# A change to a kernel

A Trainium2 kernel in raw Bass for eight cores. Each change is traced through the code before it is run; then its result is given, and at the end why.

## The inputs

From the reference program:

~~~python
D_MODEL = 1024
BATCH = 4
SEQ = 4096
DEPTH = 1
GRID_W = 64
HEAD_DIM = 64
N_NA_HEADS = D_MODEL // 128
NA_WIDTH = N_NA_HEADS * HEAD_DIM
WIN_H = 8
WIN_W = 16
N_FOURIER_GROUPS = 4
FOURIER_WIDTH = D_MODEL // 2
FOURIER_GROUP_DIM = FOURIER_WIDTH // N_FOURIER_GROUPS
IN_WIDTH = 3 * NA_WIDTH + FOURIER_WIDTH + 2 * D_MODEL
D_FF = 4 * D_MODEL
N_MOD = 6
EPS = 1e-6
def setup_inputs(seed: int = 0) -> dict:
    key = jax.random.key(seed)
    ks = jax.random.split(key, 18)
    f32 = jnp.float32
    def nrm(k, shape, fan_in):
        return jax.random.normal(k, shape, f32) * (fan_in ** -0.5)
    L = DEPTH
    return {
        "x": jax.random.normal(ks[0], (BATCH, SEQ, D_MODEL), f32),
        "c": jax.random.normal(ks[1], (BATCH, D_MODEL), f32),
        "norm1_w": 1.0 + 0.05 * jax.random.normal(ks[2], (L, D_MODEL), f32),
        "norm2_w": 1.0 + 0.05 * jax.random.normal(ks[3], (L, D_MODEL), f32),
        "w_ada": nrm(ks[4], (L, D_MODEL, N_MOD * D_MODEL), D_MODEL) * 0.5,
        "b_ada": 0.02 * jax.random.normal(ks[5], (L, N_MOD * D_MODEL), f32),
        "w_in": nrm(ks[6], (L, D_MODEL, IN_WIDTH), D_MODEL),
        "b_in": 0.02 * jax.random.normal(ks[7], (L, IN_WIDTH), f32),
        "q_norm_w": 1.0 + 0.05 * jax.random.normal(ks[8], (L, HEAD_DIM), f32),
        "k_norm_w": 1.0 + 0.05 * jax.random.normal(ks[9], (L, HEAD_DIM), f32),
        "rpb": 0.1 * jax.random.normal(ks[10], (L, N_NA_HEADS, 2 * WIN_H - 1, 2 * WIN_W - 1), f32),
        "w_na_out": nrm(ks[11], (L, NA_WIDTH, D_MODEL), NA_WIDTH),
        "w_fn_out": nrm(ks[12], (L, FOURIER_WIDTH, D_MODEL), FOURIER_WIDTH),
        "b_fn_out": 0.02 * jax.random.normal(ks[13], (L, D_MODEL), f32),
        "w_o": nrm(ks[14], (L, D_MODEL, D_MODEL), D_MODEL),
        "w_mlp_in": nrm(ks[15], (L, D_MODEL, D_FF), D_MODEL),
        "w_mlp_out": nrm(ks[16], (L, D_FF, D_MODEL), D_FF),
    }
~~~

## The kernel

This version passes the check below. Parts that the changes do not touch are left out, as marked.

~~~python
import contextlib
import numpy as np
import ml_dtypes
import concourse.bass as bass
import concourse.mybir as mybir
from concourse.bass_utils import run_bass_kernel_spmd
F32 = mybir.dt.float32
BF16 = mybir.dt.bfloat16
AF = mybir.ActivationFunctionType
ALU = mybir.AluOpType
AX = mybir.AxisListType
EPS = 1e-6
KB = 1024
ARENA_BYTES = 206 * KB
NEG = -30000.0
# ... lines 16 to 21 stand in the diff
    last = ["q0", "k0", "v0", "q1", "k1", "v1", "q2", "k2", "m0", "q3", "k3", "v2", "K0", "K1", "V0", "K2", "K3", "m1",
            "V1", "v3"]
    groups = [["q0", "q1", "q2", "k0", "q3", "k1", "v0", "k2", "v1", "k3", "v2", "v3"],
              [kind + str(idx) for kind, idx in fold], [kind + str(idx) for kind, idx in qkv], last]
    order = [(g, name) for g, names in enumerate(groups) for name in names]
    base = [[g for g, _ in order].index(i) for i in range(4)]
    inject = {}
    def put(i, *what):
        inject.setdefault(i, []).append(what)
    for g, pairs in enumerate([((0, 2), (4, 3)), ((0, 4), (9, 5)), ((0, 6), (4, 7)), ((0, 8), (7, 9), (13, 10))]):
# ... lines 32 to 44 left out
    for p in range(len(order) + LAG):
        steps += inject.get(p, [])
        if p < len(order):
# ... lines 48 to 50 left out
            steps.append(("P", p, kind, idx, o, j if kind in "qk" else -1, o not in seen))
            seen.add(o)
# ... lines 53 to 55 left out
        if p - LAG in pend:
            steps.append(("Q", pend.pop(p - LAG)))
    return steps
def filler():
    fill = [[] for _ in range(129)]
    fill[0].append(("T", 0, 0))
    fill[1].append(("T", 0, 1))
    for M in range(8):
        b = 2 + 11 * M
        if M < 6:
            fill[b + 1].append(("S", 22 + 2 * M))
            fill[b + 4].append(("S", 23 + 2 * M))
            fill[b + 6].append(("L", 11 + M))
            fill[b + 7].append(("D", 11 + M))
        for t, h, at in ((0, 0, 1), (0, 1, 3), (1, 0, 7), (1, 1, 9)):
            fill[b + at].append(("V", M, t, h, 0))
            fill[b + at + 1].append(("V", M, t, h, 1))
        for t, e, at in ((0, 0, 6), (0, 1, 7), (1, 0, 11), (1, 1, 12)):
            fill[b + at].insert(0, ("X", M, t, e))
        if M < 7:
# ... lines 76 to 86 stand in the diff
    def din(name, shape, dt=F32):
        return nc.dram_tensor(name, list(shape), dt, kind="ExternalInput").ap()
    x_d = din("x", [4096, 1024])
    smalls_d = din("smalls", [128, 115])
    cst_d = din("cst", [128, 896], BF16)
    wada_d = din("w_ada", [1024, 6144])
    bada_d = din("b_ada", [1, 6144])
# ... lines 94 to 100 stand in the diff
    wo_d = din("w_o", [1024, 1024])
    w1_d = din("w1", [1024, 4096])
# ... lines 103 to 108 stand in the diff
    wna_v = wna_d.rearrange("(a p) n -> p a n", p=128)
    wfna_v = wfna_d.rearrange("(a p) n -> p a n", p=128)
    wfnb_v = wfnb_d.rearrange("(a p) n -> p a n", p=128)
    wo_v = wo_d.rearrange("(kc p) n -> p kc n", p=128)
# ... lines 113 to 118 left out
    QK = [s for s in PROJ if s[5] >= 0]
    NQ = len(QK)
    KJ = [s[5] for s in QK if s[2] == "k"]
    NK = len(KJ)
    EVP = {s[1]: n + 1 for n, s in enumerate(s for s in PROJ if s[5] < 0)}
# ... lines 124 to 129 left out
    BEG, END, EVA, EVD = {}, {}, {}, {}
    def use_ends(key, by_act):
        END[key] = len(END) + 1
# ... lines 133 to 136 left out
    for it in range(129):
# ... lines 138 to 151 left out
    with es:
        arena = es.enter_context(nc.sbuf_tensor("arena", [128, ARENA_BYTES // 2], BF16))
        PS_all = es.enter_context(nc.psum_tensor("ps_all", [128, 4096], F32))
        def sem(name):
            return es.enter_context(nc.semaphore(name))
        def V(off, shape, dt):
            n = int(np.prod(shape[1:]))
            esz = 2 if dt == BF16 else 4
            off = int(off)
            assert off % 4 == 0 and off + n * esz <= ARENA_BYTES, (off, shape)
            v = arena[0:shape[0], off // 2:(off + n * esz) // 2]
            if dt == F32:
                v = v.bitcast(F32)
            if len(shape) == 3:
                v = v.rearrange("p (a b) -> p a b", a=shape[1])
            elif len(shape) == 4:
                v = v.rearrange("p (a b c) -> p a b c", a=shape[1], b=shape[2])
            return v
        def bank(k):
            return PS_all[:, k * 512:(k + 1) * 512]
        def pair(k):
            return PS_all[:, k * 1024:(k + 1) * 1024]
# ... lines 174 to 179 left out
        frow = [[cst[:, 384 + (2 * h + e) * 128:512 + (2 * h + e) * 128] for e in range(2)] for h in range(2)]
        smalls = V(1792, [128, 115], F32)
        c_sb, n1w, n2w, bada_pp = smalls[:, 0:8], smalls[:, 8:16], smalls[:, 16:24], smalls[:, 24:72]
        bin_pp, bfn_pp, qkw, svec = smalls[:, 72:104], smalls[:, 104:112], smalls[:, 112:114], smalls[:, 114:115]
# ... lines 184 to 195 left out
        brow = V(3 * KB, [128, 512], BF16)
# ... lines 197 to 200 left out
        hT_own = V(14 * KB, [128, 8, 2048], BF16)
        qT = V(46 * KB, [128, 4, 2048], BF16)
        kT = V(62 * KB, [128, 4, 2304], BF16)
# ... lines 204 to 219 left out
        att = [V(202 * KB + i * KB, [128, 8, 64], BF16) for i in range(2)]
        rec = [V(204 * KB + i * 32, [128, 8], F32) for i in range(2)]
        Ops = [bank(4)[:, 0:260].rearrange("p (a b) -> p a b", a=4),
               bank(5)[:, 0:260].rearrange("p (a b) -> p a b", a=4)]
# ... lines 224 to 238 stand in the diff
        t1 = [V((70 + i * 2) * KB, [128, 512], F32) for i in range(2)]
        t2 = [V((74 + i * 2) * KB, [128, 512], F32) for i in range(2)]
        stgo = [V((155 + i * 4) * KB, [128, 1024], F32) for i in range(2)]
        Wo = V(187 * KB, [128, 8, 1024], BF16)
# ... lines 243 to 252 left out
        s_cst, s_sm, s_gbc = sem("cst_in"), sem("smalls_in"), sem("gbc_in")
        s_wa, s_sc, s_rep = [sem(f"wada_in{i}") for i in range(4)], sem("silu"), sem("silu_rep")
        s_mod, s_m1, s_vk, s_ak = sem("mod1_mm"), sem("mod1_ready"), sem("dve_own"), sem("act_own")
        s_win = {k: sem(f"w{k}_in") for k in "qrkvw"}
        s_ss, s_lnx = sem("x_ss"), sem("x_ln")
        s_x, s_rst, s_xs = [sem(f"x_in{i}") for i in range(3)], sem("x_rstd"), sem("xs_ready")
# ... lines 259 to 270 stand in the diff
        s_xs2, s_tp2, s_h2 = sem("xs2_ready"), sem("tp2_done"), sem("h2T_ready")
        s_w1 = [sem("w1_in0"), sem("w1_in1")]
        s_st2, s_w2 = [sem("w2_in0"), sem("w2_in1")], sem("w2_ready")
        s_u, s_sqf, s_a, s_d, s_ac2, s_out = sem("up_mm"), sem("up_sq"), sem("up_act"), sem("down_mm"), sem("acc_add"), sem("out_done")
# ... lines 275 to 282 left out
        def spare(key):
            return bank(6 + BEG[key] % 2)
        def zcols(k1):
            return Zv[:, k1:k1 + 1] if k1 in (0, 32) else Zv[:, k1:65 - k1:64 - 2 * k1]
        def pe_program(e):
# ... lines 288 to 297 left out
            def transposes(q, half):
                b = 2 * q + half
                tp = bank_bf(b if b < 4 else 0)
                e.wait_ge(s_xs, 2 * q + 2)
# ... lines 302 to 322 left out
            for s in STEPS:
# ... lines 324 to 326 left out
                elif s[0] == "P":
# ... lines 328 to 330 left out
                    if p >= 6:
                        old = PROJ[p - 6]
                        if old[5] >= 0:
                            e.wait_ge(s_qk, old[5] + 1)
# ... lines 335 to 340 left out
                    out = bank(1 + p % 6)
                    hts = hT_own[:, :, o * 512:(o + 1) * 512] if o < 4 else hTh
                    n = 512 if o < 4 else 256
                    if kind in "qk":
                        for kc in range(8):
                            ins = e.matmul(out[:, 0:n], lhsT=Wqkv["qk".index(kind)][:, kc, idx * 128:(idx + 1) * 128],
# ... lines 347 to 359 left out
                    else:
                        e.wait_ge(s_wa2, 16 * (idx + 1))
                        ins = mod2(out, idx)
                    ins.then_inc(s_pj)
                elif s[0] == "Q":
                    j = s[1]
                    n = 512 if QK[j][4] < 4 else 256
                    e.wait_ge(s_sq, j + 1)
                    if j >= 1:
                        e.wait_ge(s_ln, j)
                    e.matmul(bank(7)[:, 0:n], lhsT=bones, rhs=sq[j % 3][:, 0:n], start=True,
# ... lines 371 to 383 stand in the diff
                e.wait_ge(s_fin, 2 * lp + 2)
                spare_free(e, key)
                tpa = spare(key).bitcast(BF16)
                attf = att[lp % 2].rearrange("p a b -> p (a b)")
                for hp in range(4):
                    ins = e.transpose(out=tpa[:, hp * 128:(hp + 1) * 128], in_=attf[:, hp * 128:(hp + 1) * 128],
                                      identity=ident)
                ins.then_inc(s_mu)
            def fill(f):
                if f[0] == "T":
                    _, M, half = f
                    e.wait_ge(s_xs, 2 * (9 + M) + 2)
# ... lines 396 to 402 left out
                    ins.then_inc(s_mu)
                elif f[0] == "V":
# ... lines 405 to 410 left out
                    for kc in range(4 * part, 4 * part + 4):
                        lhsT = hTs[M % 2][:, kc, t * 128:(t + 1) * 128] if h == 1 else hT_own[:, kc, 2 * M + t::16]
                        ins = e.matmul(spare(key), lhsT=lhsT, rhs=Wup[:, kc, :], start=(kc == 0), stop=(kc == 7))
                    if part == 1:
                        ins.then_inc(s_mu)
                elif f[0] == "X":
# ... lines 417 to 419 left out
                    e.matmul(spare(f), lhsT=frow[0][x], rhs=Vb[2 * t], start=True, stop=False)
                    e.matmul(spare(f), lhsT=frow[1][x], rhs=Vb[2 * t + 1], start=False, stop=True).then_inc(s_mu)
                elif f[0] == "m":
                    e.wait_ge(s_wa2, 16 * (f[1] + 1))
                    spare_free(e, f)
# ... lines 425 to 450 stand in the diff
                e.wait_ge(s_P, it + 1)
                if h % 4 == 0 and lp >= 1:
                    e.wait_ge(s_fin, 2 * (lp - 1) + h // 4 + 1)
                c1, nt = max(lp + 2, 3), 4 if lp < 2 else 5
                for jj in range(nt):
                    ins = e.matmul(Ops[h // 4][:, h % 4, :], lhsT=Pb[it % 4][:, jj * 128:(jj + 1) * 128],
                                   rhs=Vaug[:, c1 - jj, h, :], start=(jj == 0), stop=(jj == nt - 1))
                ins.then_inc(s_PV)
                if h == 3 and lp > 0:
                    att_tp(lp - 1)
            att_tp(15)
# ... lines 462 to 468 stand in the diff
            for it in range(32):
                oc, tb = it // 4, it % 4
# ... lines 471 to 482 stand in the diff
                             stop=(hp == 3))
                for gq in range(4):
                    ins = e.matmul(bank(kb + 3), lhsT=Wfn[:, gq, oA], rhs=YT[:, gq, cols], start=(gq == 0),
                                   stop=(gq == 3))
# ... lines 487 to 502 left out
            for g in range(16):
                if g >= 2:
                    e.wait_ge(s_acc, g - 1)
                for half in range(2):
                    hc = slice(half * 512, (half + 1) * 512)
                    for oc in range(8):
                        ins = e.matmul(pair(g % 2)[:, hc], lhsT=mT[:, oc, g * 128:(g + 1) * 128], rhs=Wo[:, oc, hc],
                                       start=(oc == 0), stop=(oc == 7))
# ... lines 511 to 514 left out
            def up(i):
# ... lines 516 to 518 left out
                for fc in range(8):
# ... lines 520 to 522 left out
                    for kc in range(8):
                        ins = e.matmul(bank(n % 4), lhsT=W1q[qt % 2][:, kc, fc * 128:(fc + 1) * 128],
# ... lines 525 to 548 left out
        def act_program(e):
# ... lines 550 to 553 left out
            def rnorm(q):
                st = stat[:, 2 * q:2 * q + 2]
                e.wait_ge(s_ss, 2 * q + 2)
                e.activation(out=st, in_=st, func=AF.Ln, scale=1.0, bias=eps1k).then_inc(s_lnx)
                e.wait_ge(s_lnx, q + 1)
                e.activation(out=st, in_=st, func=AF.Exp, scale=-0.5).then_inc(s_rst)
# ... lines 560 to 568 left out
            for s in STEPS:
# ... lines 570 to 574 left out
                elif s[0] == "P" and s[5] >= 0:
# ... lines 576 to 581 left out
                    e.activation(out=sq[j % 3][:, 0:n], in_=bank(1 + p % 6)[:, 0:n], func=AF.Square,
                                 bias=bin_pp[:, bcol:bcol + 1], scale=1.0).then_inc(s_sq)
                elif s[0] == "Q":
# ... lines 585 to 588 left out
                    if j >= 2:
                        e.wait_ge(s_qk, j - 1)
                    e.activation(out=rs, in_=bank(7)[:, 0:n], func=AF.Ln, scale=1.0, bias=eps64).then_inc(s_ln)
                    e.wait_ge(s_ln, j + 1)
                    e.activation(out=rs, in_=rs, func=AF.Exp, scale=-0.5).then_inc(s_rs)
                elif s[0] == "E":
                    h = s[1]
                    e.wait_ge(s_bt[h], 16)
# ... lines 597 to 603 stand in the diff
            def fill(f):
                if f[0] == "S":
                    e.wait_ge(s_ss, f[1])
                    square(f[1])
                elif f[0] == "L":
                    rnorm(f[1])
                elif f[0] == "V" and f[4] == 1:
                    _, M, t, h, _ = f
                    e.wait_ge(s_mu, END[f[:4]])
                    if M >= 1:
                        e.wait_ge(s_mu, END[("X", M - 1, t, 1)])
                    e.activation(out=Vb[2 * t + h], in_=spare(f[:4]), func=AF.Copy).then_inc(s_mA)
                elif f[0] == "X" and f[3] == 1:
                    _, M, t, _ = f
                    e.wait_ge(s_mu, END[f])
                    if M >= 1:
                        e.wait_ge(s_x1w[t], 32 * M)
                    e.activation(out=X1b[t][:, 1, :], in_=spare(f), func=AF.Copy).then_inc(s_mA)
                elif f[0] == "Z":
                    k1 = f[1]
                    w = 1 if k1 in (0, 32) else 2
                    zin = spare(f).rearrange("p (b s g l) -> p b s g l", b=2, s=2, l=8)
                    e.wait_ge(s_mu, END[f])
                    if k1 == 0:
                        e.wait_ge(s_PV, 96)
                    e.activation(out=zcols(k1)[64:128], in_=zin[64:128, 1, 0:w], func=AF.Copy).then_inc(s_zB)
            e.wait_ge(s_qk, NQ)
            exp(0)
            exp(1)
            for it in range(128):
                if it + 2 < 128:
                    exp(it + 2)
                for f in FILL[it]:
                    fill(f)
            for f in FILL[128]:
                fill(f)
            for it in range(32):
                oc, kb, st = it // 4, 4 * (it % 2), it % 2
# ... lines 642 to 644 left out
                e.activation(out=sa[st], in_=bank(kb), func=AF.Sigmoid, bias=bin_pp[:, 16 + oc:17 + oc],
                             scale=1.0).then_inc(s_sa)
                e.activation(out=sbg[st], in_=bank(kb + 1), func=AF.Sigmoid, bias=bin_pp[:, 24 + oc:25 + oc],
                             scale=1.0).then_inc(s_sb)
            e.wait_ge(s_wo, 8)
            for g in range(16):
# ... lines 651 to 655 left out
                e.activation(out=st, in_=st, func=AF.Ln, scale=1.0, bias=eps1k).then_inc(s_ak)
                own += 1
                e.wait_ge(s_ak, own)
                e.activation(out=st, in_=st, func=AF.Exp, scale=-0.5).then_inc(s_ak)
# ... lines 660 to 663 left out
                e.activation(out=xs2[g % 4], in_=acc[g], func=AF.Copy, scale=st).then_inc(s_xs2)
            for n in range(128):
# ... lines 666 to 668 left out
                e.activation(out=sqf[n % 2], in_=bank(n % 4), func=AF.Square).then_inc(s_sqf)
        def dve_program(e):
# ... lines 671 to 683 left out
            def scale_x(q):
                e.wait_ge(s_rst, q + 1)
                if q >= 11:
                    e.wait_ge(s_mu, END[("T", q - 11, 1)])
                elif q >= 2:
                    e.wait_ge(s_tp, 2 * (q - 2) + 2)
                for n in (2 * q, 2 * q + 1):
                    e.tensor_scalar(out=xs[n % 4], in0=xin[n % 3], scalar1=stat[:, n:n + 1], scalar2=None,
                                    op0=ALU.mult).then_inc(s_xs)
# ... lines 693 to 695 left out
            e.tensor_tensor(out=ppx[:, 0:16], in0=bank(7)[:, 0:16], in1=bada_pp[:, 0:16], op=ALU.add).then_inc(s_vk)
            own += 1
            e.wait_ge(s_vk, own)
            e.scalar_tensor_tensor(out=gs1, in0=ppx[:, 8:16], scalar=1.0, in1=n1w32, op0=ALU.add,
                                   op1=ALU.mult).then_inc(s_m1)
            e.wait_ge(s_m1, 1)
            def mod2(out, i, signal):
                sec, half = (4 + i) // 2, (4 + i) % 2
                if sec in (2, 5):
# ... lines 705 to 707 left out
                    e.tensor_tensor(out=dst, in0=out, in1=dst, op=ALU.add).then_inc(signal)
                else:
                    c0 = (sec - 1) * 8 + half * 4
                    e.tensor_tensor(out=ppx[:, c0:c0 + 4], in0=out[:, 0:4],
                                    in1=bada_pp[:, sec * 8 + half * 4:sec * 8 + half * 4 + 4], op=ALU.add).then_inc(signal)
            for s in STEPS:
# ... lines 714 to 727 left out
                elif s[0] == "P":
# ... lines 729 to 733 left out
                    if kind == "v":
                        e.tensor_copy(out=Vaug[:, 4 * o + idx, :, 0:64],
                                      in_=bank(k).rearrange("p (a b) -> p a b", a=8)).then_inc(s_pe_ev)
                    elif kind == "w":
                        e.tensor_copy(out=Wup[:, idx, :], in_=bank(k)).then_inc(s_pe_ev)
                    elif kind == "b":
                        e.tensor_copy(out=brow[64:65, :], in_=bank(k)[64:65, :]).then_inc(s_pe_ev)
                    else:
                        mod2(bank(k), idx, s_pe_ev)
                elif s[0] == "Q":
# ... lines 744 to 755 left out
                    e.scalar_tensor_tensor(out=dst, in0=bank(1 + p % 6)[:, 0:n], scalar=bin_pp[:, bcol:bcol + 1],
                                           in1=rstd[j % 2][:, 0:n], op0=ALU.add, op1=ALU.mult).then_inc(s_qk)
            def probs(it):
                lp, h = ITEMS[it]
                e.wait_ge(s_ex, it + 1)
                if it < 8:
                    e.wait_ge(s_bte, h + 1)
# ... lines 763 to 774 left out
            def att_norm(lp, half):
                hs = slice(half * 4, half * 4 + 4)
                e.wait_ge(s_rec, 2 * lp + half + 1)
                if lp >= 2 and half == 0:
                    e.wait_ge(s_mu, END[("att", lp - 2)])
                e.tensor_tensor(out=att[lp % 2][:, hs, :], in0=Ops[half][:, :, 0:64],
                                in1=bc(rec[lp % 2][:, hs].unsqueeze(2), [128, 4, 64]), op=ALU.mult).then_inc(s_fin)
            def att_out(lp):
                key = ("att", lp)
                e.wait_ge(s_mu, END[key])
                e.tensor_tensor(out=attT[:, :, lp * 128:(lp + 1) * 128],
                                in0=spare(key).bitcast(BF16)[:, 0:512].rearrange("p (a b) -> p a b", a=4),
                                in1=bc(bin_pp[:, 8:12].unsqueeze(2), [128, 4, 128]), op=ALU.add).then_inc(s_mD)
            def fill(f):
                if f[0] == "T":
                    _, M, half = f
                    tp = spare(f).bitcast(BF16)
                    e.wait_ge(s_mu, END[f])
                    if half == 0:
                        if M >= 2:
                            e.wait_ge(s_mu, END[("V", M - 2, 1, 1)])
                        else:
                            e.wait_ge(s_pj, NP)
                    for k in range(4):
                        kc = 4 * half + k
                        ins = e.tensor_scalar(out=hTs[M % 2][:, kc, :], in0=tp[:, k * 256:(k + 1) * 256],
                                              scalar1=gs1[:, kc:kc + 1], scalar2=sh1[:, kc:kc + 1], op0=ALU.mult,
                                              op1=ALU.add)
# ... lines 803 to 805 left out
                elif f[0] == "X" and f[3] == 0:
                    _, M, t, _ = f
                    e.wait_ge(s_mu, END[f])
                    if M >= 1:
                        e.wait_ge(s_x1w[t], 32 * M)
                    e.tensor_copy(out=X1b[t][:, 0, :], in_=spare(f)).then_inc(s_mD)
                elif f[0] == "m":
                    e.wait_ge(s_mu, END[f])
                    mod2(spare(f), f[1], s_mD)
                elif f[0] == "Z":
# ... lines 816 to 828 stand in the diff
            for it, (lp, h) in enumerate(ITEMS):
                if h == 4:
                    att_rec(lp, 0)
                if h == 0 and lp >= 1:
# ... lines 833 to 839 left out
                for f in FILL[it]:
                    fill(f)
# ... lines 842 to 846 left out
            for f in FILL[128]:
                fill(f)
            e.wait_ge(s_mD, len(EVD))
            e.scalar_tensor_tensor(out=gs2, in0=ppx[:, 24:32], scalar=1.0, in1=n2w32, op0=ALU.add,
                                   op1=ALU.mult).then_inc(s_m2)
            for it in range(32):
                oc, kb, st = it // 4, 4 * (it % 2), it % 2
# ... lines 854 to 856 left out
                e.tensor_tensor(out=t1[st], in0=bank(kb + 2), in1=sa[st], op=ALU.mult).then_inc(s_t1)
                e.wait_ge(s_sb, it + 1)
                e.scalar_tensor_tensor(out=t2[st].rearrange("p (l c) -> p l c", l=8),
                                       in0=bank(kb + 3).rearrange("p (c l) -> p l c", l=8),
                                       scalar=bfn_pp[:, oc:oc + 1], in1=sbg[st].rearrange("p (l c) -> p l c", l=8),
                                       op0=ALU.add, op1=ALU.mult).then_inc(s_t2)
            e.wait_ge(s_m2, 1)
            def h2(q):
                for half in range(2):
                    b = 2 * q + half
                    e.wait_ge(s_tp2, b + 1)
                    for k in range(4):
                        kc = 4 * half + k
                        ins = e.tensor_scalar(out=h2T[:, kc, q * 256:(q + 1) * 256],
                                              in0=bank_bf(4 + half)[:, k * 256:(k + 1) * 256],
                                              scalar1=gs2[:, kc:kc + 1], scalar2=sh2[:, kc:kc + 1], op0=ALU.mult,
                                              op1=ALU.add)
                    ins.then_inc(s_h2)
            for g in range(16):
                e.wait_ge(s_C, g + 1)
                e.wait_ge(s_xr[g % 4], 16 * (g // 4 + 1))
                e.tensor_tensor(out=acc[g], in0=pair(g % 2), in1=acc[g], op=ALU.add).then_inc(s_acc)
# ... lines 879 to 881 left out
            def relu2(i):
                if i >= 2:
                    e.wait_ge(s_d, 8 * (i - 1))
                for fc in range(8):
                    n = 8 * i + fc
                    e.wait_ge(s_sqf, n + 1)
                    e.scalar_tensor_tensor(out=aTq[i % 2][:, fc, :], in0=bank(n % 4), scalar=0.0, in1=sqf[n % 2],
                                           op0=ALU.is_gt, op1=ALU.mult).then_inc(s_a)
            relu2(0)
            for i in range(16):
# ... lines 892 to 894 left out
                for tl in range(4):
                    for half in range(2):
                        n, g = 8 * i + 2 * tl + half, 4 * tb + tl
                        hc = slice(half * 512, (half + 1) * 512)
# ... lines 899 to 901 left out
                        e.tensor_tensor(out=acc[g][:, hc], in0=bank(4 + n % 4), in1=acc[g][:, hc], op=ALU.add).then_inc(s_ac2)
        def pool_program(e):
            for nb in range(4):
                e.dma_start(out=wada_buf[nb], in_=wada_v[:, :, nb * 512:(nb + 1) * 512]).then_inc(s_wa[nb], 16)
            for i in range(2):
                e.dma_start(out=Wqkv[0][:, :, 256 * i:256 * i + 256],
                            in_=win_v[:, :, 256 * i:256 * i + 256]).then_inc(s_win["qr"[i]], 16)
            for i, kind in ((1, "k"), (2, "v")):
                for hf in range(2):
                    ks = slice(4 * hf, 4 * hf + 4)
                    e.dma_start(out=Wqkv[i][:, ks, :], in_=win_v[:, ks, i * 512:(i + 1) * 512]).then_inc(s_win[kind], 16)
            def wada2_in(i):
                e.dma_start(out=wada2, in_=wada_v[:, :, (4 + i) * 512:(5 + i) * 512]).then_inc(s_wa2, 16)
            for s in STEPS:
                if s[0] == "P":
                    p = s[1]
                    if p == 4:
                        e.wait_ge(s_pj, 4)
                        for hf in range(2):
                            gs = slice(2 * hf, 2 * hf + 2)
                            e.dma_start(out=wuT[:, gs, :], in_=wuT_v[:, gs, :]).then_inc(s_win["w"], 16)
                    elif p in (16, 20):
                        e.wait_ge(s_pj, p)
                        for h in range(p - 16, p - 12):
                            e.dma_start(out=btab[:, h, :], in_=btab_d[:, h * BT_HEAD:(h + 1) * BT_HEAD]).then_inc(s_bt[h], 16)
                    elif p == PWB + 2:
                        e.wait_ge(s_pj, PWB + 1)
                        wada2_in(0)
                    elif p - 1 in PM:
                        e.wait_ge(s_pj, p)
                        wada2_in(1 + PM.index(p - 1))
                elif s[0] == "Q" and s[1] in KJ:
                    j = s[1]
                    i, (_, p, _, idx, o, _, _) = KJ.index(j), QK[j]
                    n = 512 if o < 4 else 256
                    e.wait_ge(s_qk, j + 1)
                    e.tensor_scalar(out=kT[:, idx, o * 512:o * 512 + n], in0=kf[i % 2][:, 0:n], scalar1=kw8, scalar2=None,
                                    op0=ALU.mult).then_inc(s_kw)
            e.wait_ge(s_pj, NP)
            e.dma_start(out=Wna, in_=wna_v).then_inc(s_wna, 16)
# ... lines 942 to 956 stand in the diff
                e.wait_ge(s_t1, it + 1)
                e.wait_ge(s_t2, it + 1)
                e.tensor_tensor(out=mT[:, it // 4, (it % 4) * 512:(it % 4 + 1) * 512], in0=t1[it % 2], in1=t2[it % 2],
                                op=ALU.add).then_inc(s_m)
                if it % 3 == 2 and nwo < 8:
                    e.wait_ge(s_so[nwo % 2], 16 * (nwo // 2 + 1))
                    e.tensor_tensor(out=Wo[:, nwo, :], in0=stgo[nwo % 2], in1=gate1_bc, op=ALU.mult).then_inc(s_wo)
# ... lines 964 to 966 left out
                    e.dma_start(out=W1q[qt % 2][:, kc, :],
                                in_=w1_v[:, kc, qt * 1024:(qt + 1) * 1024]).then_inc(s_w1[qt % 2], 16)
            def w2(qt, fc):
                i = qt * 8 + fc
# ... lines 971 to 976 stand in the diff
            e.wait_ge(s_C, 16)
            for qt in range(1, 4):
                if qt >= 2:
                    e.wait_ge(s_u, 32 * (qt - 1))
# ... lines 981 to 985 left out
        def sp_program(e):
            e.dma_start(out=smalls, in_=smalls_d).then_inc(s_sm, 16)
            e.dma_start(out=cst, in_=cst_d).then_inc(s_cst, 16)
            def x_in(n):
                if n >= 3:
                    e.wait_ge(s_xs, n - 2)
# ... lines 992 to 1001 left out
            def rows_out(M, t):
                e.wait_ge(s_mD, EVD[("X", M, t, 0)])
                e.wait_ge(s_mA, EVA[("X", M, t, 1)])
# ... lines 1005 to 1040 stand in the diff
                e.dma_start(out=stgo[i % 2], in_=wo_v[:, i, :]).then_inc(s_so[i % 2], 16)
            def w2_in(i):
                if i >= 2:
                    e.wait_ge(s_w2, i - 1)
# ... lines 1045 to 1048 left out
            for g in range(16):
                if g >= 4:
                    e.wait_ge(s_acc, g - 3)
                e.dma_start(out=acc[g], in_=x_d[g * 128:(g + 1) * 128, :]).then_inc(s_xr[g % 4], 16)
# ... lines 1053 to 1077 left out
def _rows(hf):
    return np.arange(64) if hf == 0 else np.arange(63, -1, -1)
def _bias_tables(rpb, hf):
    R = _rows(hf)
# ... lines 1082 to 1084 left out
    cs = np.clip(qcol - 8, 0, 48)
    colok = (kcol[:, None] >= cs[None, :]) & (kcol[:, None] <= cs[None, :] + 15)
    cidx = np.clip(kcol[:, None] - qcol[None, :] + 15, 0, 30)
    for n, (lp, m) in enumerate([(0, m) for m in range(6, 2, -1)] + [(2, m) for m in range(4, -6, -1)]):
        for a in range(2):
            e = m % 2
            krow, qrow = R[2 * lp + e + m + a], R[2 * lp + e]
# ... lines 1092 to 1095 left out
            blk = np.where(colok[None], vals, NEG).astype(np.float32)
            tab[a * 64:(a + 1) * 64, :, n * 64:(n + 1) * 64] = blk.transpose(1, 0, 2)
    return np.ascontiguousarray(tab.reshape(128, 8 * BT_HEAD))
_DFT_CACHE = {}
def _dft_tables(hf):
    if hf in _DFT_CACHE:
        return _DFT_CACHE[hf]
    R = _rows(hf)
    frow = np.zeros((128, 2, 2, 2, 64))
    kp = np.arange(64)
# ... lines 1106 to 1112 stand in the diff
    n2 = np.arange(64)
    tw = np.zeros((33, 128, 2, 2, 32))
    for k1 in range(33):
        for s in range(2):
            k = (k1 if s == 0 else 64 - k1) + 64 * R[:32]
            th = 2 * np.pi * ((n2[:, None] * k[None, :]) % 4096) / 4096.0
            sg = 1.0 if s == 0 else -1.0
            tw[k1, 0:64, 0, s] = np.cos(th) * scale
            tw[k1, 64:128, 0, s] = sg * np.sin(th) * scale
            tw[k1, 0:64, 1, s] = np.sin(th) * scale
# ... lines 1123 to 1131 stand in the diff
    return np.ascontiguousarray(np.asarray(v, np.float32).reshape(n, 128).T)
_NC_CACHE = {}
def make_in_maps(inputs):
    f = lambda k: np.asarray(inputs[k], np.float32)
# ... lines 1136 to 1139 left out
    fc = np.where(cc[None, :] <= 64, np.cos(2 * np.pi * np.outer(cc, cc) / 128.0),
                  -np.sin(2 * np.pi * np.outer(cc, cc - 64) / 128.0))
    bones = np.zeros((128, 128))
    bones[:64, :64] = 1.0
    bones[64:, 64:] = 1.0
    ia = np.where(cc <= 64, cc, cc - 64)
    ib = (128 - ia) % 128
    svec = np.where((cc == 0) | (cc == 64), 0.0, np.where(cc < 64, 1.0, -1.0)).astype(np.float32)[:, None]
    w_fn = f("w_fn_out")[0].reshape(4, 128, 1024)
    w_in = f("w_in")[0]
    shared = {
        "w_ada": np.ascontiguousarray(f("w_ada")[0]),
        "b_ada": np.ascontiguousarray(f("b_ada")[0].reshape(1, 6144)),
        "w_in": np.ascontiguousarray(w_in),
        "wu_t": np.ascontiguousarray(w_in[:, 1536:2048].T),
        "w_na": np.ascontiguousarray(f("w_na_out")[0]),
        "wfn_a": np.ascontiguousarray(w_fn[:, ia].reshape(512, 1024)),
        "wfn_b": np.ascontiguousarray(w_fn[:, ib].reshape(512, 1024)),
        "w_o": np.ascontiguousarray(f("w_o")[0]),
        "w1": np.ascontiguousarray(f("w_mlp_in")[0]),
        "w2": np.ascontiguousarray(f("w_mlp_out")[0]),
    }
    qkw = np.stack([np.tile(f("q_norm_w")[0], 2), np.tile(f("k_norm_w")[0], 2)], axis=1)
    btabs = [_bias_tables(rpb, hf) for hf in range(2)]
    in_maps = []
    for core in range(8):
# ... lines 1166 to 1172 stand in the diff
            [_pp(c[b], 8), _pp(f("norm1_w")[0], 8), _pp(f("norm2_w")[0], 8), _pp(f("b_ada")[0], 48),
             _pp(f("b_in")[0], 32), _pp(f("b_fn_out")[0], 8), qkw, svec], axis=1))
# ... lines 1175 to 1181 stand in the diff
    out = np.empty((4, 4096, 1024), dtype)
    for core in range(8):
        b, hf = core // 2, core % 2
        R = _rows(hf)[:32]
        o = np.asarray(results[core]["out"]).reshape(32, 64, 1024)
        out[b].reshape(64, 64, 1024)[R] = o
    return out
def kernel(**inputs):
# ... lines 1190 to 1193 left out
    res = run_bass_kernel_spmd(nc, in_maps, core_ids=list(range(8)))
    return assemble(res.results)
~~~

## The check

Each version is built for the chip and then run in the instruction-level simulator with its race detector on. The run must end, and the outputs must be finite and agree with the reference within bounds. A version can fail by a data race, a semaphore race, a deadlock, NaN or inf, wrong values, a read of memory that it has not written, or a refusal by the build. The simulator fills memory that was never written with NaN and refuses most reads of bytes that still belong to an earlier tile.

## Change 1, to the kernel above

~~~diff
--- before.py
+++ after.py
@@ -16,6 +16,7 @@
 LAG = 2
 BT_PARTS = (((0, 0, 256), (256, 384, 256)), ((0, 128, 128), (128, 384, 384)), ((0, 256, 640),))
 BT_HEAD = 896
+ZORD = [0, 32] + list(range(1, 32))
 def phase_a_steps():
     qkv = [(kind, idx) for idx in range(4) for kind in "qkv"]
     fold = [x for i in range(8) for x in (qkv[i], ("w", i))] + [("b", 0)] + qkv[8:]
@@ -76,11 +77,11 @@
             fill[b + 5].append(("T", M + 1, 0))
             fill[b + 10].append(("T", M + 1, 1))
     for i in range(6):
-        fill[8 + 16 * i].append(("m", 2 + i))
-    for k1 in range(33):
-        fill[min(97 + k1, 128)].append(("Z", k1))
+        fill[8 + 10 * i].append(("m", 2 + i))
+    for i, k1 in enumerate(ZORD):
+        fill[102 + 26 * i // 33].append(("Z", k1))
     for r in range(8):
-        fill[98 + 3 * r].append(("F", r))
+        fill[73 + 3 * r].append(("F", r))
     return fill
 def build_program():
     nc = bass.Bass("TRN2", target_bir_lowering=False)
@@ -94,7 +95,8 @@
     win_d = din("w_in", [1024, 4096])
     wuT_d = din("wu_t", [512, 1024])
     btab_d = din("btab", [128, 8 * BT_HEAD])
-    tw_d = din("tw", [11, 128, 384], BF16)
+    tw_d = din("tw", [16, 128, 256], BF16)
+    twb_d = din("twb", [1, 128], BF16)
     wna_d = din("w_na", [512, 1024])
     wfna_d = din("wfn_a", [512, 1024])
     wfnb_d = din("wfn_b", [512, 1024])
@@ -103,6 +105,7 @@
     w2_d = din("w2", [4096, 1024])
     out_d = nc.dram_tensor("out", [2048, 1024], F32, kind="ExternalOutput").ap()
     S_d = nc.dram_tensor("scr_rows", [64, 64, 512], BF16, kind="Internal").ap()
+    S_v = S_d.rearrange("(k h) n c -> k (h n) c", h=2)
     win_v = win_d.rearrange("(kc p) n -> p kc n", p=128)
     wuT_v = wuT_d.rearrange("(g p) n -> p g n", p=128)
     wada_v = wada_d.rearrange("(kc p) n -> p kc n", p=128)
@@ -224,15 +227,18 @@
         hTs = [V((131 + i * 4) * KB, [128, 8, 256], BF16) for i in range(2)]
         Vb = [V((80 + i) * KB, [128, 512], BF16) for i in range(4)]
         X1b = [V((139 + i * 2) * KB, [128, 2, 512], BF16) for i in range(2)]
-        Xc = [V(155 * KB + i * 3840, [128, 3, 512], BF16) for i in range(2)]
-        Tc = [V(155 * KB + i * 3840 + 3072, [128, 3, 128], BF16) for i in range(2)]
+        XC_OFF = [155 * KB, 155 * KB + 2560, 155 * KB + 5120, 187 * KB, 187 * KB + 2560]
+        Xc = [V(o, [128, 2, 512], BF16) for o in XC_OFF]
+        Tc = [V(o + 2048, [128, 2, 128], BF16) for o in XC_OFF]
+        twb = V(205 * KB, [128, 128], BF16)
         YT = V(80 * KB, [128, 4, 2048], BF16)
         Zv = YT.rearrange("p g (b c l) -> p c (g b) l", b=4, c=64)
-        WgA = V(163 * KB, [128, 8, 1024], BF16)
-        WgB = V(131 * KB, [128, 8, 1024], BF16)
+        WgA = [V(o * KB, [128, 8, 256], BF16) for o in (171, 175, 163, 167)]
+        WgB = [V(o * KB, [128, 8, 256], BF16) for o in (143, 139, 131, 135)]
         Wna = V(147 * KB, [128, 4, 1024], BF16)
         Wfn = V(179 * KB, [128, 4, 1024], BF16)
-        stga, stgb = V(187 * KB, [128, 512], F32), V(189 * KB, [128, 512], F32)
+        stga = [V(o * KB, [128, 512], F32) for o in (187, 191)]
+        stgb = [V(o * KB, [128, 512], F32) for o in (189, 84)]
         mT = V(96 * KB, [128, 8, 2048], BF16)
         sa = [V((62 + i * 2) * KB, [128, 512], F32) for i in range(2)]
         sbg = [V((66 + i * 2) * KB, [128, 512], F32) for i in range(2)]
@@ -259,12 +265,12 @@
         s_tp, s_tpe = sem("tp_done"), sem("hT_ready")
         s_pj, s_pe_ev = sem("proj_done"), sem("proj_out")
         s_sq, s_bn, s_ln, s_rs, s_qk, s_kw = sem("qk_sq"), sem("qk_sum"), sem("qk_ln"), sem("qk_rstd"), sem("qk_normed"), sem("k_weighted")
-        s_bt, s_bte, s_wa2, s_m2 = [sem(f"btab_in{i}") for i in range(8)], sem("btab_exp"), sem("wada2_in"), sem("mod2_ready")
+        s_twb, s_bt, s_bte, s_wa2, s_m2 = sem("twb_in"), [sem(f"btab_in{i}") for i in range(8)], sem("btab_exp"), sem("wada2_in"), sem("mod2_ready")
         s_S, s_ex, s_P, s_PV = sem("scores"), sem("exp"), sem("probs"), sem("pv")
         s_rec, s_fin = sem("att_rec"), sem("att_norm")
         s_mu, s_mA, s_mD = sem("spare_mm"), sem("spare_act"), sem("spare_dve")
-        s_x1w, s_xc, s_zB = [sem("x1_out0"), sem("x1_out1")], [sem("xc_in0"), sem("xc_in1")], sem("z_lower")
-        s_wna, s_wg, s_wf, s_wfn = sem("wna_in"), sem("wg_in"), sem("wf_in"), sem("wfn_ready")
+        s_x1w, s_xc, s_zB = [sem("x1_out0"), sem("x1_out1")], [sem(f"xc_in{i}") for i in range(5)], sem("z_lower")
+        s_wna, s_wg, s_wf, s_wfn = sem("wna_in"), [sem(f"wg_in{i}") for i in range(4)], [sem("wf_in0"), sem("wf_in1")], sem("wfn_ready")
         s_mg, s_sa, s_sb, s_t1, s_t2, s_m = sem("mg_mm"), sem("sig_a"), sem("sig_b"), sem("mg_t1"), sem("mg_t2"), sem("mT_ready")
         s_so, s_wo = [sem("wo_in0"), sem("wo_in1")], sem("wo_ready")
         s_xr, s_C, s_acc = [sem(f"xr_in{i}") for i in range(4)], sem("wo_mm"), sem("acc_x1")
@@ -371,13 +377,15 @@
                              stop=True).then_inc(s_bn)
             def scores(it):
                 lp, h = ITEMS[it]
-                c1, hp, pr = max(lp + 2, 3), h // 2, slice(64 * (h % 2), 64 * (h % 2) + 64)
+                c1, hp = max(lp + 2, 3), h // 2
                 if it >= 2:
-                    e.wait_ge(s_ex, it - 1)
+                    e.wait_ge(s_ex, it)
                 for jj in range(4 if lp < 2 else 5):
-                    ins = e.matmul(pair(it % 2)[:, jj * 128:(jj + 1) * 128],
-                                   lhsT=kT[pr, hp, (c1 - jj) * 128:(c1 - jj + 1) * 128],
-                                   rhs=qT[pr, hp, lp * 128:(lp + 1) * 128], start=True, stop=True)
+                    for t in range(2):
+                        pr = slice(64 * t, 64 * t + 64)
+                        ins = e.matmul(pair(t)[:, jj * 128:(jj + 1) * 128],
+                                       lhsT=kT[pr, hp, (c1 - jj) * 128:(c1 - jj + 1) * 128],
+                                       rhs=qT[pr, hp, lp * 128:(lp + 1) * 128], start=True, stop=True)
                 ins.then_inc(s_S)
             def att_tp(lp):
                 key = ("att", lp)
@@ -425,26 +433,27 @@
                     mod2(spare(f), f[1]).then_inc(s_mu)
                 elif f[0] == "Z":
                     k1 = f[1]
-                    c, sl = k1 // 3, k1 % 3
-                    kk = 64 if k1 in (0, 32) else 128
-                    if sl == 0:
-                        e.wait_ge(s_xc[c % 2], 48 * (c // 2 + 1))
+                    c, sl = k1 % 32 // 2, k1 % 2
+                    rows = slice(64 if k1 == 32 else 0, 64 if k1 == 0 else 128)
+                    if k1 == 0:
+                        e.wait_ge(s_twb, 16)
+                    if k1 % 2 == 0:
+                        e.wait_ge(s_xc[c % 5], 32 * (c // 5 + 1))
                     spare_free(e, f)
                     for g in range(4):
                         gs = slice(g * 128, (g + 1) * 128)
                         zo = spare(f).rearrange("p (t g l) -> p g t l", t=4, g=4)[:, g]
-                        ins = e.matmul(zo, lhsT=Xc[c % 2][0:kk, sl, gs], rhs=Tc[c % 2][0:kk, sl, :],
+                        ins = e.matmul(zo, lhsT=Xc[c % 5][rows, sl, gs], rhs=Tc[c % 5][rows, sl, :],
                                        start=True, stop=(k1 != 0))
                         if k1 == 0:
-                            ins = e.matmul(zo, lhsT=brow[64:65, gs], rhs=Tc[0][64:65, 0, :], start=False, stop=True)
+                            ins = e.matmul(zo, lhsT=brow[64:65, gs], rhs=twb[64:65, :], start=False, stop=True)
                     ins.then_inc(s_mu)
             e.wait_ge(s_qk, NQ)
             e.wait_ge(s_kw, NK)
             e.wait_ge(s_pe_ev, len(EVP))
             scores(0)
-            scores(1)
             for it, (lp, h) in enumerate(ITEMS):
-                if it + 2 < 128:
+                if it % 2 == 0 and it + 2 < 128:
                     scores(it + 2)
                 for f in FILL[it]:
                     fill(f)
@@ -462,7 +471,6 @@
             for f in FILL[128]:
                 fill(f)
             e.wait_ge(s_ex, 128)
-            e.wait_ge(s_wg, 128)
             e.wait_ge(s_wna, 16)
             e.wait_ge(s_wfn, 8)
             e.wait_ge(s_mD, len(EVD))
@@ -471,12 +479,15 @@
                 kb = 4 * (it % 2)
                 cols = slice(tb * 512, (tb + 1) * 512)
                 oA = slice(oc * 128, (oc + 1) * 128)
+                oG = slice((oc % 2) * 128, (oc % 2 + 1) * 128)
+                if it % 8 == 0:
+                    e.wait_ge(s_wg[it // 8], 32)
                 if it >= 2:
                     e.wait_ge(s_t2, it - 1)
                 for kc in range(8):
-                    e.matmul(bank(kb), lhsT=WgA[:, kc, oA], rhs=hT_own[:, kc, cols], start=(kc == 0), stop=(kc == 7))
+                    e.matmul(bank(kb), lhsT=WgA[oc // 2][:, kc, oG], rhs=hT_own[:, kc, cols], start=(kc == 0), stop=(kc == 7))
                 for kc in range(8):
-                    e.matmul(bank(kb + 1), lhsT=WgB[:, kc, oA], rhs=hT_own[:, kc, cols], start=(kc == 0),
+                    e.matmul(bank(kb + 1), lhsT=WgB[oc // 2][:, kc, oG], rhs=hT_own[:, kc, cols], start=(kc == 0),
                              stop=(kc == 7))
                 for hp in range(4):
                     e.matmul(bank(kb + 2), lhsT=Wna[:, hp, oA], rhs=attT[:, hp, cols], start=(hp == 0),
@@ -597,7 +608,7 @@
                     e.activation(out=btab[:, h, :], in_=btab[:, h, :], func=AF.Exp).then_inc(s_bte)
             def exp(it):
                 nk = 512 if it < 16 else 640
-                e.wait_ge(s_S, it + 1)
+                e.wait_ge(s_S, it // 2 + 1)
                 if it >= 3:
                     e.wait_ge(s_P, it - 2)
                 e.activation(out=tmpS[it % 3][:, 0:nk], in_=pair(it % 2)[:, 0:nk], func=AF.Exp).then_inc(s_ex)
@@ -816,13 +827,13 @@
                     k1 = f[1]
                     w = 1 if k1 in (0, 32) else 2
                     zin = spare(f).rearrange("p (b s g l) -> p b s g l", b=2, s=2, l=8)
-                    e.wait_ge(s_zB, k1 + 1)
+                    e.wait_ge(s_zB, ZORD.index(k1) + 1)
                     e.tensor_copy(out=zcols(k1)[0:65], in_=zin[0:65, 0, 0:w]).then_inc(s_mD)
                 elif f[0] == "F":
                     r = f[1]
-                    e.wait_ge(s_wf, 32 * (r + 1))
-                    e.scalar_tensor_tensor(out=Wfn[:, r // 2, (r % 2) * 512:(r % 2 + 1) * 512], in0=stgb, scalar=svec,
-                                           in1=stga, op0=ALU.mult, op1=ALU.add).then_inc(s_wfn)
+                    e.wait_ge(s_wf[r % 2], 32 * (r // 2 + 1))
+                    e.scalar_tensor_tensor(out=Wfn[:, r // 2, (r % 2) * 512:(r % 2 + 1) * 512], in0=stgb[r % 2], scalar=svec,
+                                           in1=stga[r % 2], op0=ALU.mult, op1=ALU.add).then_inc(s_wfn)
             e.wait_ge(s_qk, NQ)
             probs(0)
             probs(1)
@@ -942,15 +953,18 @@
             for i in range(3, 8):
                 e.wait_ge(s_mu, END[("m", i - 1)])
                 wada2_in(i)
+            e.wait_ge(s_mu, END[("m", 7)])
+            for i in range(2):
+                e.dma_start(out=WgA[i], in_=win_v[:, :, 2048 + 256 * i:2304 + 256 * i]).then_inc(s_wg[i], 16)
             e.wait_ge(s_mu, END[("V", 7, 1, 1)])
-            e.wait_ge(s_mu, END[("m", 7)])
             e.wait_ge(s_x1w[0], 32 * 8)
             e.wait_ge(s_x1w[1], 32 * 8)
-            for kc in range(0, 8, 2):
-                e.dma_start(out=WgA[:, kc:kc + 2, :], in_=win_v[:, kc:kc + 2, 2048:3072]).then_inc(s_wg, 16)
-                e.dma_start(out=WgB[:, kc:kc + 2, :], in_=win_v[:, kc:kc + 2, 3072:4096]).then_inc(s_wg, 16)
+            e.wait_ge(s_xc[15 % 5], 32 * (15 // 5 + 1))
+            for i in range(1, 4):
+                if i >= 2:
+                    e.dma_start(out=WgA[i], in_=win_v[:, :, 2048 + 256 * i:2304 + 256 * i]).then_inc(s_wg[i], 16)
+                e.dma_start(out=WgB[i], in_=win_v[:, :, 3072 + 256 * i:3328 + 256 * i]).then_inc(s_wg[i], 16)
             e.wait_ge(s_PV, 128)
-            e.wait_ge(s_wfn, 8)
             e.wait_ge(s_mD, len(EVD))
             nwo = 0
             for it in range(32):
@@ -971,6 +985,7 @@
                 e.wait_ge(s_st2[i % 2], 16 * (i // 2 + 1))
                 e.tensor_tensor(out=W2q[qt % 2][:, fc, :], in0=stg2[i % 2], in1=gate2_bc, op=ALU.mult).then_inc(s_w2)
             e.wait_ge(s_mg, 32)
+            e.wait_ge(s_xr[3], 16)
             w1(0)
             for fc in range(8):
                 w2(0, fc)
@@ -1005,36 +1020,37 @@
                 for c in range(2):
                     e.dma_start(out=S_d[:, 2 * M + t + 16 * c::32, :],
                                 in_=X1b[t][64 * c:64 * c + 64]).then_inc(s_x1w[t], 16)
-            for M in range(8):
+            def wfn_in(r):
+                if r >= 2:
+                    e.wait_ge(s_wfn, r - 1)
+                cs = slice((r % 2) * 512, (r % 2 + 1) * 512)
+                e.dma_start(out=stga[r % 2], in_=wfna_v[:, r // 2, cs]).then_inc(s_wf[r % 2], 16)
+                e.dma_start(out=stgb[r % 2], in_=wfnb_v[:, r // 2, cs]).then_inc(s_wf[r % 2], 16)
+            def cols_in(c):
+                i = c % 5
+                if c >= 5:
+                    e.wait_ge(s_mu, END[("Z", 2 * (c - 5) + 1)])
+                e.dma_start(out=Xc[i], in_=S_v[2 * c:2 * c + 2].rearrange("k p c -> p k c")).then_inc(s_xc[i], 16)
+                e.dma_start(out=Tc[i].rearrange("p a b -> p (a b)"), in_=tw_d[c]).then_inc(s_xc[i], 16)
+            for M in range(6):
                 if M >= 1:
                     rows_out(M - 1, 1)
                 rows_out(M, 0)
                 for n in (24 + 2 * M, 25 + 2 * M):
                     if n < 34:
                         x_in(n)
-            rows_out(7, 1)
+            rows_out(5, 1)
+            e.wait_ge(s_xs, 34)
+            for r in range(8):
+                wfn_in(r)
+                if r % 2 == 1:
+                    rows_out(6 + r // 4, r // 2 % 2)
             e.wait_ge(s_x1w[0], 32 * 8)
             e.wait_ge(s_x1w[1], 32 * 8)
-            def cols_in(c):
-                if c >= 2:
-                    e.wait_ge(s_mu, END[("Z", 3 * (c - 2) + 2)])
-                ks = slice(1 if c == 0 else 0, 2 if c == 10 else 3)
-                e.dma_start(out=Xc[c % 2][0:64], in_=S_d[3 * c:3 * c + 3].rearrange("k n c -> n k c")).then_inc(s_xc[c % 2], 16)
-                e.dma_start(out=Xc[c % 2][64:128, ks, :],
-                            in_=S_d[32 + 3 * c + ks.start:32 + 3 * c + ks.stop].rearrange("k n c -> n k c")).then_inc(s_xc[c % 2], 16)
-                e.dma_start(out=Tc[c % 2].rearrange("p a b -> p (a b)"), in_=tw_d[c]).then_inc(s_xc[c % 2], 16)
-            def wfn_in(r):
-                if r >= 1:
-                    e.wait_ge(s_wfn, r)
-                cs = slice((r % 2) * 512, (r % 2 + 1) * 512)
-                e.dma_start(out=stga, in_=wfna_v[:, r // 2, cs]).then_inc(s_wf, 16)
-                e.dma_start(out=stgb, in_=wfnb_v[:, r // 2, cs]).then_inc(s_wf, 16)
-            e.wait_ge(s_xs, 34)
-            for c in range(11):
+            e.wait_ge(s_wfn, 8)
+            for c in range(16):
                 cols_in(c)
-                if c < 8:
-                    wfn_in(c)
-            e.wait_ge(s_mu, END[("Z", 32)])
+            e.wait_ge(s_mu, END[("Z", ZORD[-1])])
             for i in range(8):
                 if i >= 2:
                     e.wait_ge(s_wo, i - 1)
@@ -1106,7 +1122,8 @@
     for i in range(128):
         for h in range(2):
             n1 = R[i // 4 + 32 * h]
-            phi = np.where(kp <= 32, np.cos(2 * np.pi * n1 * kp / 64.0), -np.sin(2 * np.pi * n1 * (kp - 32) / 64.0))
+            kq = np.where(kp == 1, 32, kp // 2)
+            phi = np.where((kp % 2 == 0) | (kp == 1), np.cos(2 * np.pi * n1 * kq / 64.0), -np.sin(2 * np.pi * n1 * kq / 64.0))
             frow[i, h, (i // 2) % 2, i % 2] = phi
     frow = frow.reshape(128, 512)
     scale = 1.0 / np.sqrt(4096.0 * 128.0)
@@ -1123,9 +1140,11 @@
             tw[k1, 64:128, 1, s] = -sg * np.cos(th) * scale
     tw[0, 64:128] = 0.0
     tw[32, 64:128] = 0.0
-    tw[0, 64, 0, 0, :] = np.where(R[:32] == 0, 4096.0 * scale, 0.0)
-    tw = tw.reshape(11, 3, 128, 128).transpose(0, 2, 1, 3).reshape(11, 128, 384)
-    res = frow.astype(ml_dtypes.bfloat16), np.ascontiguousarray(tw.astype(ml_dtypes.bfloat16))
+    twb = np.zeros((1, 2, 2, 32))
+    twb[0, 0, 0] = np.where(R[:32] == 0, 4096.0 * scale, 0.0)
+    tw[0, 64:128] = tw[32, 0:64]
+    tw = tw[:32].reshape(16, 2, 128, 128).transpose(0, 2, 1, 3).reshape(16, 128, 256)
+    res = [t.astype(ml_dtypes.bfloat16) for t in (frow, np.ascontiguousarray(tw), twb.reshape(1, 128))]
     _DFT_CACHE[hf] = res
     return res
 def _pp(v, n):
@@ -1166,7 +1185,7 @@
         b, hf = core // 2, core % 2
         R = _rows(hf)
         xl = np.ascontiguousarray(x[b].reshape(64, 64, 1024)[R].reshape(4096, 1024))
-        frow, tw = _dft_tables(hf)
+        frow, tw, twb = _dft_tables(hf)
         m = dict(shared)
         m["x"] = xl
         m["smalls"] = np.ascontiguousarray(np.concatenate(
@@ -1175,7 +1194,7 @@
         m["cst"] = np.ascontiguousarray(np.concatenate(
             [np.eye(128), bones, fc, frow.astype(np.float64)], axis=1).astype(ml_dtypes.bfloat16))
         m["btab"] = btabs[hf]
-        m["tw"] = tw
+        m["tw"], m["twb"] = tw, twb
         in_maps.append(m)
     return in_maps
 def assemble(results, dtype=np.float32):
~~~

### Trace

1. Hunks in order.
- `ZORD`: Z order becomes 0, 32, 1..31.
- `filler`: m at 8+10i, Z at 102+26i//33, F at 73+3r.
- Inputs: `tw` becomes [16,128,256]; new input `twb` [1,128].
- `S_v`: a view of the scratch that pairs rows k and k+32.
- Buffers: five `Xc`/`Tc` slots, `twb` at 205 KB, four `WgA` and four `WgB` pieces, two `stga`/`stgb`.
- Semaphores: `s_twb`, five `s_xc`, four `s_wg`, two `s_wf`.
- PE `scores`: two heads per call, PSUM pairs 0 and 1.
- PE Z: new rows, slots and waits; the merge waits on `s_wg[it // 8]`.
- ACT `exp`: waits on `it // 2 + 1`.
- DVE: `ZORD.index`, and two F slots.
- Pool: gate-weight loads split; new `s_xr[3]` wait.
- SP: `wfn_in` moved ahead of `cols_in`, `cols_in` rewritten.
- Host: frequency order, folded `tw`, separate `twb`.

2. Does the schedule still fit its range? Z: i=0 gives 102, i=16 gives 102+416//33=114, i=32 gives 102+832//33=127. F gives 73 to 94, m gives 8 to 58. All lie inside the 129 lists, and all 33 values of k1 appear once.

3. Scores. `scores(0)` writes `pair(0)` from partitions 0-63 and `pair(1)` from 64-127, so the two row tiles lie within banks 0-1 and 2-3. The Trainium skill's PSUM page warns about different row tiles in the same bank; these are different banks. The single increment rides on the last matmul, and the TensorE page says matmuls complete in program order, so it covers both heads.

Trip it=2: `e.wait_ge(s_ex, it)` needs 2 exps, that is exp(0) and exp(1), the readers of both pairs. Trip 126 needs 126. `exp(3)` waits for 3//2+1=2 increments, given by scores(0) and scores(2). `exp(127)` waits for 64, and there are 64 calls. Can this form a circle? At PE trip it (even), scores(it+2) needs exp(it+1), which ACT issues at trip it-1 before that trip's fills and which needs scores(it) from PE trip it-2. `e.wait_ge(s_P, it - 2)` inside exp(it+1) asks for probs(it-2). Nothing printed there needs a later PE trip.

4. F and `wfn_in`. SP runs `wfn_in(0)`, `wfn_in(1)`, then `rows_out(6,0)`; r=3 gives (6,1), r=5 (7,0), r=7 (7,1). Fill M=6 starts at 68, so its X items stand at 74, 75, 79, 80; M=7 starts at 79, so 85, 86, 90, 91. `wfn_in(3)` needs `s_wfn` 2, from F(1) at 76. X(7,0) waits for `s_x1w[0]` 224, from `rows_out(6,0)`, which SP reaches early. X(7,1) at 90 needs `rows_out(6,1)`, which comes after F(1) and X(6,1) at 80. F(6) at 91 needs `wfn_in(6)`, whose predecessor `rows_out(7,0)` needs X at 85-86 and whose own wait needs F(4) at 85. No circle. Counts: slot r%2 gets 32 per load, so r=7 waits for 32*4=128 on `s_wf[1]`, and it gets that. `stgb[1]` at 84 KB lies inside `YT`; Z writes there only after the chain `s_wfn` 8, `cols_in`, `s_xc`, PE Z, `s_mu`. Any earlier tenants of 84-86 KB and 191-193 KB are in lines left out.

5. Column chunks. c=0 holds rows 0 and 1 in partitions 0-63 or 64-127 by h: `S_v[2*c:2*c+2]` gives k, (h n), c, hence 128 partitions. Z(0) takes slot 0 sl 0 partitions 0-63; Z(32) has c = 32%32//2 = 0, the same slot, partitions 64-127. Z(1) is sl 1. Slot 0 is refilled for c=5 after `END[("Z", 1)]`, third in `ZORD`, so Z(0) and Z(32) have finished. Chunk 15: slot 0, wait 32*4=128, and chunks 0, 5, 10, 15 give four times 32. Correct. Host: `tw[0, 64:128] = tw[32, 0:64]` puts frequency 32's twiddles where Z(32) reads.

6. `twb`. Who writes it? PE at Z(0) has `e.wait_ge(s_twb, 16)` and then `rhs=twb[64:65, :]`. The name enters at `twb_d = din(...)`, at `twb = V(205 * KB, ...)`, in the sem line and in the host map. Searching each added line of the SP, Pool, ACT and DVE hunks for a `dma_start` into `twb` or a `.then_inc(s_twb`: SP's loads go to `stga`, `stgb`, `Xc`, `Tc`; Pool's go to `WgA`, `WgB`; the ACT hunk changes one wait; the DVE hunks hold no DMA. None writes `twb`.

Could a left-out line do it? Those lines are common to both versions, and the old kernel has neither `twb_d` nor `s_twb`. The hunk headers' line offsets also run on (+1, +2, +3, +6, +8, +9, +8, +11, +14, +15, +16, +17, +19), so they show no sign of a missing hunk. `s_twb` therefore stays 0.

7. Following the wait. PE reaches FILL[102], first Z item k1=0, and blocks at 0 of 16. No scores, PV or spare matmul follows. ACT then stops at `END[("Z", 0)]` in `s_mu`, DVE at `s_zB`, SP at `END[("Z", 1)]` for chunk 5, and Pool at `s_xc[0]` 128. Nothing frees PE: every other queue waits on it, directly or through another.

8. Gate weights, as a second place. Pool issues `WgA[0]`, `WgA[1]`, then for i=1: `WgB[1]`; i=2: `WgA[2]`, `WgB[2]`; i=3: `WgA[3]`, `WgB[3]`. `s_wg[1..3]` reach 32, but `s_wg[0]` reaches only 16. `WgB[0]` at 143 KB has no load in any hunk, and PE at it=0 of the merge waits `e.wait_ge(s_wg[0], 32)`. That wait could never be met either, later than Z(0).

9. Remaining spots. `twb` ends at 205 KB + 256 bytes, under 206 KB. The Z(0) accumulation mixes a 0-63 operand and a row-64 operand in one bank, with different row tiles, as the old code did; the Trainium skill warns of collisions there, so this is not proved safe. `WgA[0]` and `WgA[1]` at 171-179 KB are written after `END[("m", 7)]`; the former tenant is declared in left-out lines. `s_xr[3]` at 16 is met by SP's g=3 load, which has no `s_acc` wait.

10. Weighing. The unmet `s_twb` wait is certain on every schedule and stops PE at trip 102; the short `s_wg[0]` count is also certain but later. The possible overlaps in unseen lines and the row-tile question are only possible. Forecast: the run should hang, with PE waiting for `s_twb` at 16.

Verdict before the run: it deadlocks (chance of passing: 2 in 100).

### Result

The version deadlocked.

~~~text
DeadlockException: Deadlock detected!
simulate(): machine quiescent with 5 timeline(s) still parked — deadlock:
  Core 0: PE is stuck at I-3017 (EventSemaphore, just before kernel.py:446): twb_in (Sem135) is 0 and must be >= 16. Nothing found on this core adds to it.
  Core 0: SP is stuck at I-11240 (EventSemaphore, just before kernel.py:1033): spare_mm (Sem153) is 98 and must be >= 101. PE I-3027 (Matmult, kernel.py:449) would add 1, but comes 10 instructions after I-3017, where PE is stuck; 36 more instructions would add to it.
  Core 0: PL is stuck at I-10845 (EventSemaphore, just before kernel.py:966): xc_in0 (Sem158) is 32 and must be >= 128. SP I-11241 (DMACopy, kernel.py:1033) would add 16, but comes 1 instruction after I-11240, where SP is stuck; 5 more instructions would add to it.
  Core 0: ACT is stuck at I-7986 (EventSemaphore, just before kernel.py:640): spare_mm (Sem153) is 98 and must be >= 99. PE I-3027 (Matmult, kernel.py:449) would add 1, but comes 10 instructions after I-3017, where PE is stuck; 36 more instructions would add to it.
  Core 0: DVE is stuck at I-9748 (EventSemaphore, just before kernel.py:831): z_lower (Sem163) is 0 and must be >= 1. ACT I-7988 (Activation, kernel.py:640) would add 1, but comes 2 instructions after I-7986, where ACT is stuck; 32 more instructions would add to it.
~~~

## Trying a fix

Steps 6 and 7 found it: `twb_in` (Sem135) stays 0 of 16 because nothing loads `twb`, so PE parks at `e.wait_ge(s_twb, 16)` and the other four queues behind it. Step 8's missing `WgB[0]` load is the same slip. The repair supplies both loads.

~~~diff
--- before.py
+++ after.py
@@ -961,5 +961,5 @@
             e.wait_ge(s_x1w[1], 32 * 8)
             e.wait_ge(s_xc[15 % 5], 32 * (15 // 5 + 1))
-            for i in range(1, 4):
+            for i in range(4):
                 if i >= 2:
                     e.dma_start(out=WgA[i], in_=win_v[:, :, 2048 + 256 * i:2304 + 256 * i]).then_inc(s_wg[i], 16)
@@ -1049,4 +1049,5 @@
             e.wait_ge(s_x1w[1], 32 * 8)
             e.wait_ge(s_wfn, 8)
+            e.dma_start(out=twb[64:65, :], in_=twb_d).then_inc(s_twb, 16)
             for c in range(16):
                 cols_in(c)
~~~

`s_twb` reaches 16 after SP's wait for `s_wfn` 8, which needs no Z item, and row 64 is all that PE reads. `s_wg[0]` reaches 32, with `WgB[0]` written behind the waits that guarded these bytes before. The remaining risk is a tenant of 205 KB in left-out lines, or a fault in the merge or in the new `s_xr[3]` wait that the stop hid. The printed counts favour a pass. Chance of passing: 84 in 100.

The patched version passed the check.

The pass confirms that both waits are now met and that the 205 KB view, a guess at left-out lines, raised no fault in the simulator; the patched version was not run on a chip. The patch cures the fault. In it the load of `WgB[0]`, at 143 KB, also waits for chunk 15's count, though `Xc` and `Tc` lie elsewhere. No run tested either hunk alone.

## Why change 1 failed

A wait for a positive count on a semaphore that nothing raises never ends. Before the change the constant row lay in `Tc[0]`, came with the `tw_d` load and was covered by the `s_xc` wait, and `s_wg` counted eight whole DMAs up to 128. A chip would hang too, since the failing code holds no producer for `s_twb`.

The trace in hindsight. Step 6 decided it, and step 7 named all five parked queues. Step 1 is false about `S_v`, where it says "pairs rows k and k+32", and step 5 about "c=0 holds rows 0 and 1". In `"(k h) n c -> k (h n) c"` with `h=2`, h is the inner index, so rows 2k and 2k+1 are paired, and c=0 holds rows 0 to 3. Its slice 0 holds rows 0 and 1. Step 3's "Trip it=2" and "Trip 126" name the arguments of `scores`, not trips of the loop: PE issues `scores(2)` at trip 0 and `scores(126)` at trip 124. The awaited counts of 2 and 126 hold. None of this touches the cause.

Step 8's second fault is real by the code: `s_wg[0]` gains 16 against a wait for 32. The failing run stopped before it, and the patched version loads `WgB[0]`. Step 9's row-tile doubt about Z(0) stays open for a chip; the `WgA` former tenants rested on left-out lines.

To carry over. When a change splits a loaded table into a new tensor with its own semaphore, or one load into several pieces, find for each new wait the DMAs that raise it and add their increments up to the awaited count.
